# Startup reordering of row loads, weight splits and norm work, and a TensorE path for the first token tile of the final residual sum

A Trainium2 kernel in raw Bass, reviewed for correctness before it was run.

## The reference

~~~python
import math
import jax, jax.numpy as jnp
from jax import lax
import numpy as np
D_MODEL = 2048
BATCH = 1
SEQ = 256
DEPTH = 1
DEC_BATCH = 1
DEC_SEQ = 256
PAST_LEN = 128
HEAD_DIM = 128
NA_HEADS = 8
GQA_Q_HEADS = 8
GQA_KV_HEADS = 2
GRID_W = 64
NA_ROWS_MAX = 8
NA_COLS = 16
NA_QCOL_BLOCK = 16
NA_KCOL_BLOCK = NA_QCOL_BLOCK + NA_COLS
Q_BLOCK = 128
ROPE_THETA = 10000.0
PLE_DIM = 256
D_FF = -(-8 * D_MODEL // (3 * 256)) * 256
RMS_EPS = 1e-6
NEG_INF = -1e30
NA_WIDTH = NA_HEADS * HEAD_DIM
GQA_Q_WIDTH = GQA_Q_HEADS * HEAD_DIM
GQA_KV_WIDTH = GQA_KV_HEADS * HEAD_DIM
IN_COLS = 3 * NA_WIDTH + GQA_Q_WIDTH + 2 * GQA_KV_WIDTH + 2 * D_MODEL
kernel_name = "hybrid_natten_gqa_sandwich_encoder"
def rmsnorm(x, g):
    xf = x.astype(jnp.float32)
    y = xf * lax.rsqrt(jnp.mean(xf * xf, axis=-1, keepdims=True) + RMS_EPS)
    return (y * g.astype(jnp.float32)).astype(x.dtype)
def neighbourhood_attention(q, k, v, rpb):
    B, S, H, Dh = q.shape
    rows = S // GRID_W
    kh = min(NA_ROWS_MAX, rows)
    n_cb = GRID_W // NA_QCOL_BLOCK
    scale = 1.0 / math.sqrt(Dh)
    qc = np.arange(GRID_W).reshape(n_cb, NA_QCOL_BLOCK)
    cs = np.clip(qc - NA_COLS // 2, 0, GRID_W - NA_COLS)
    kc0 = np.clip(np.arange(n_cb) * NA_QCOL_BLOCK - NA_COLS // 2, 0, GRID_W - NA_KCOL_BLOCK)
    kc = kc0[:, None] + np.arange(NA_KCOL_BLOCK)
    col_ok = (kc[:, None, :] >= cs[..., None]) & (kc[:, None, :] < cs[..., None] + NA_COLS)
    dc_idx = np.clip(kc[:, None, :] - qc[..., None], -(NA_COLS - 1), NA_COLS - 1) + NA_COLS - 1
    col_bias = rpb.astype(jnp.float32)[:, :, dc_idx]
    col_ok = jnp.asarray(col_ok)[None, None, :, :, None, :]
    qg = q.reshape(B, rows, n_cb, NA_QCOL_BLOCK, H, Dh)
    kg = k.reshape(B, rows, GRID_W, H, Dh)[:, :, kc]
    vg = v.reshape(B, rows, GRID_W, H, Dh)[:, :, kc]
    def row_step(r):
        rs = jnp.clip(r - kh // 2, 0, rows - kh)
        q_r = lax.dynamic_index_in_dim(qg, r, axis=1, keepdims=False)
        k_r = lax.dynamic_slice_in_dim(kg, rs, kh, axis=1)
        v_r = lax.dynamic_slice_in_dim(vg, rs, kh, axis=1)
        s = jnp.einsum('bjqhd,bijkhd->bhjqik', q_r, k_r,
                       preferred_element_type=jnp.float32) * scale
        dr_idx = rs + jnp.arange(kh) - r + NA_ROWS_MAX - 1
        bias = jnp.take(col_bias, dr_idx, axis=1).transpose(0, 2, 3, 1, 4)
        s = jnp.where(col_ok, s + bias[None], NEG_INF)
        pr = jax.nn.softmax(s, axis=(-2, -1))
        return jnp.einsum('bhjqik,bijkhd->bjqhd', pr.astype(v.dtype), v_r)
    out = lax.map(row_step, jnp.arange(rows))
    return out.transpose(1, 0, 2, 3, 4, 5).reshape(B, S, H * Dh)
def axial_rope(x):
    S = x.shape[1]
    t = jnp.arange(S)
    half = x.shape[-1] // 2
    inv_freq = ROPE_THETA ** (-jnp.arange(0, half, 2, dtype=jnp.float32) / half)
    xf = x.astype(jnp.float32)
    def rot(xs, pos):
        ang = pos.astype(jnp.float32)[:, None] * inv_freq[None, :]
        cos = jnp.concatenate([jnp.cos(ang), jnp.cos(ang)], axis=-1)[None, :, None, :]
        sin = jnp.concatenate([jnp.sin(ang), jnp.sin(ang)], axis=-1)[None, :, None, :]
        x1, x2 = jnp.split(xs, 2, axis=-1)
        return xs * cos + jnp.concatenate([-x2, x1], axis=-1) * sin
    y = jnp.concatenate([rot(xf[..., :half], t // GRID_W), rot(xf[..., half:], t % GRID_W)], axis=-1)
    return y.astype(x.dtype)
def gqa_attention(q, k, v):
    B, S, Hq, Dh = q.shape
    Hkv = k.shape[2]
    G = Hq // Hkv
    nb = S // Q_BLOCK
    scale = 1.0 / math.sqrt(Dh)
    qb = q.reshape(B, nb, Q_BLOCK, Hkv, G, Dh).transpose(1, 0, 2, 3, 4, 5)
    def block(q_blk):
        s = jnp.einsum('bqhgd,bkhd->bhgqk', q_blk, k, preferred_element_type=jnp.float32) * scale
        pr = jax.nn.softmax(s, axis=-1)
        return jnp.einsum('bhgqk,bkhd->bqhgd', pr.astype(v.dtype), v)
    o = lax.map(block, qb)
    return o.transpose(1, 0, 2, 3, 4, 5).reshape(B, S, Hq * Dh)
def encoder_layer(h, p_l, g_pre_mix, w_in, rpb, g_q, g_k, w_branch_a, w_branch_b, w_out,
                  g_post_mix, g_pre_ffn, w_ffn_in, w_ffn_out, g_post_ffn, w_ple, w_ple_gate, g_ple):
    B, S, _ = h.shape
    xn = rmsnorm(h, g_pre_mix)
    proj = xn @ w_in
    offs = np.cumsum([NA_WIDTH, NA_WIDTH, NA_WIDTH, GQA_Q_WIDTH, GQA_KV_WIDTH, GQA_KV_WIDTH, D_MODEL])
    qa, ka, va, qb, kb, vb, gate_a, gate_b = jnp.split(proj, offs, axis=-1)
    qa = qa.reshape(B, S, NA_HEADS, HEAD_DIM)
    ka = ka.reshape(B, S, NA_HEADS, HEAD_DIM)
    va = va.reshape(B, S, NA_HEADS, HEAD_DIM)
    qb = axial_rope(rmsnorm(qb.reshape(B, S, GQA_Q_HEADS, HEAD_DIM), g_q))
    kb = axial_rope(rmsnorm(kb.reshape(B, S, GQA_KV_HEADS, HEAD_DIM), g_k))
    vb = vb.reshape(B, S, GQA_KV_HEADS, HEAD_DIM)
    ya = neighbourhood_attention(qa, ka, va, rpb) @ w_branch_a
    yb = gqa_attention(qb, kb, vb) @ w_branch_b
    mix = (jax.nn.sigmoid(gate_a) * ya + jax.nn.sigmoid(gate_b) * yb) @ w_out
    h = h + rmsnorm(mix, g_post_mix)
    gu = rmsnorm(h, g_pre_ffn) @ w_ffn_in
    g, u = jnp.split(gu, 2, axis=-1)
    h = h + rmsnorm((jax.nn.silu(g) * u) @ w_ffn_out, g_post_ffn)
    e = p_l @ w_ple
    h = h + rmsnorm(jax.nn.sigmoid(h @ w_ple_gate) * e, g_ple)
    return h
def setup_inputs(seed: int = 0) -> dict:
    key = jax.random.key(seed)
    ks = jax.random.split(key, 24)
    f32 = jnp.float32
    def w(k, shape, fan_in):
        return jax.random.normal(k, shape, f32) * fan_in ** -0.5
    def gain(k, shape):
        return 1.0 + 0.1 * jax.random.normal(k, shape, f32)
    return {
        "x_prompt": jax.random.normal(ks[0], (BATCH, SEQ, D_MODEL), f32),
        "x_sample": jax.random.normal(ks[1], (DEC_BATCH, DEC_SEQ, D_MODEL), f32),
        "p_prompt": jax.random.normal(ks[2], (DEPTH, BATCH, SEQ, PLE_DIM), f32),
        "p_sample": jax.random.normal(ks[3], (DEPTH, DEC_BATCH, DEC_SEQ, PLE_DIM), f32),
        "g_pre_mix": gain(ks[4], (DEPTH, D_MODEL)),
        "w_in": w(ks[5], (DEPTH, D_MODEL, IN_COLS), D_MODEL),
        "rpb": 0.1 * jax.random.normal(ks[6], (DEPTH, NA_HEADS, 2 * NA_ROWS_MAX - 1, 2 * NA_COLS - 1), f32),
        "g_q": gain(ks[7], (DEPTH, HEAD_DIM)),
        "g_k": gain(ks[8], (DEPTH, HEAD_DIM)),
        "w_branch_a": w(ks[9], (DEPTH, NA_WIDTH, D_MODEL), NA_WIDTH),
        "w_branch_b": w(ks[10], (DEPTH, GQA_Q_WIDTH, D_MODEL), GQA_Q_WIDTH),
        "w_out": w(ks[11], (DEPTH, D_MODEL, D_MODEL), D_MODEL),
        "g_post_mix": gain(ks[12], (DEPTH, D_MODEL)),
        "g_pre_ffn": gain(ks[13], (DEPTH, D_MODEL)),
        "w_ffn_in": w(ks[14], (DEPTH, D_MODEL, 2 * D_FF), D_MODEL),
        "w_ffn_out": w(ks[15], (DEPTH, D_FF, D_MODEL), D_FF),
        "g_post_ffn": gain(ks[16], (DEPTH, D_MODEL)),
        "w_ple": w(ks[17], (DEPTH, PLE_DIM, D_MODEL), PLE_DIM),
        "w_ple_gate": w(ks[18], (DEPTH, D_MODEL, D_MODEL), D_MODEL),
        "g_ple": gain(ks[19], (DEPTH, D_MODEL)),
    }
def reference(x_prompt, x_sample, p_prompt, p_sample, g_pre_mix, w_in, rpb, g_q, g_k,
              w_branch_a, w_branch_b, w_out, g_post_mix, g_pre_ffn, w_ffn_in, w_ffn_out,
              g_post_ffn, w_ple, w_ple_gate, g_ple):
    h_p = x_prompt
    h_s = x_sample
    for i in range(DEPTH):
        lw = (g_pre_mix[i], w_in[i], rpb[i], g_q[i], g_k[i], w_branch_a[i], w_branch_b[i], w_out[i],
              g_post_mix[i], g_pre_ffn[i], w_ffn_in[i], w_ffn_out[i], g_post_ffn[i],
              w_ple[i], w_ple_gate[i], g_ple[i])
        h_p = encoder_layer(h_p, p_prompt[i], *lw)
        h_s = encoder_layer(h_s, p_sample[i], *lw)
    y_prompt = h_p
    y_sample = h_s
    return (y_prompt, y_sample)
_drawn_inputs = setup_inputs
def setup_inputs(seed=0):
    import zlib
    import numpy as np
    out = dict(_drawn_inputs(seed))
    spreads = {}
    factors = {}
    for name, (base, spread) in spreads.items():
        noise = np.random.default_rng([zlib.crc32(name.encode()), seed]).standard_normal(out[name].shape)
        drawn = base * np.exp(spread * noise) if base else spread * noise
        out[name] = __import__('jax').numpy.asarray(drawn.astype(out[name].dtype))
    for name, factor in factors.items():
        out[name] = (out[name] * factor).astype(out[name].dtype)
    return out
~~~

## The kernel before

This version passed the check below.

Parts that the change does not touch are left out, as marked.

~~~python
from contextlib import ExitStack
import numpy as np
import concourse.bass as bass
from concourse import mybir
F32 = mybir.dt.float32
F32R = mybir.dt.float32r
ALU = mybir.AluOpType
ACT = mybir.ActivationFunctionType
AX_X = mybir.AxisListType.X
P = 128
T = 512
GROUPS = 2
S = T // GROUPS
TT = T // P
D = 2048
KT = D // P
DH = 128
HEADS = 8
KV = 2
PER_KV = HEADS // KV
GRID = 64
NA_COLS = 16
NA_ROWS_MAX = 8
DF = 5632
FT = DF // P
CH = 4
CHUNKS = FT // CH
PLE = 256
EPS = 1e-6
SCALE = DH ** -0.5
NEG = -1e30
HALF = 8
PADC = 128
E_ROWS = 6
T_QA, T_KA, T_VA, T_QB, T_KB, T_VB = 0, HEADS, 2 * HEADS, 3 * HEADS, 4 * HEADS, 4 * HEADS + KV
T_GA = 4 * HEADS + 2 * KV
T_GB = T_GA + KT
HEAD_UNITS = 4
GROUP_UNITS = 2 + PER_KV * HEAD_UNITS
PRODUCTS = 7
GATE_UNITS = 4
GATE_PAIRS = KT - GATE_UNITS
SKIP_GATES = PRODUCTS * GATE_PAIRS // 2
N_ATT = GATE_UNITS + SKIP_GATES
N_GATES = N_ATT + KV * GROUP_UNITS
N_BRANCH = N_GATES + GATE_UNITS
N_OUT = N_BRANCH + KT
N_EMBED_A = N_OUT + KT
N_FFN = N_EMBED_A + 1
IN_UNITS = 2 * CH
PAIRS = FT - CH
H_GATES = 2 * GATE_UNITS
H_SEVEN = 2 * (N_FFN + IN_UNITS) - PRODUCTS * GATE_PAIRS
N_FO = N_FFN + IN_UNITS + PRODUCTS * PAIRS // 2
SKIP = SKIP_GATES + PRODUCTS * PAIRS // 2
FO_CHUNKS = ((0, 12), (12, 12), (24, 12), (36, 8))
N_EMBED_B = N_FO + FT
N_PLE = N_EMBED_B + 1
NORM_FFN_IN = 1 + KV * (1 + PER_KV)
MIX, FFN, PLE_N = range(3)
G_PRE, G_POST, G_FFN, G_PFFN, G_PLE = range(5)
B_SCORE, B_PT, B_NORM, B_MISC = 2, 4, 6, 7
GATE_BANKS = (6, 5, 4, 3)
B_X_NORM = 7
FB = D // T
WIDE_BANKS = (4, 0, 4, 0)
IN_BANKS = (6, 7, 2, 3, 4, 5, 0, 1)
TURN_A_BANKS = (4, 5, 0, 1, 2, 3)
TURN_B_BANKS = (0, 1, 2, 3)
TURN_A_AFTER = (2, 2, 5, 6, 7, 8)
TURN_B_AFTER = (12, 12, 12, 12)
B_H_NORM = 5
D_BANKS = (6, 7) * 8
# ... lines 74 to 85 left out
ATT_TILES = 2 * (GATE_UNITS // 2 + GATE_PAIRS)
END_TILES = ATT_TILES + KV * GROUP_UNITS
BLOCK_ENDS = tuple(plain(n) for n in (*(N_OUT + 4 * f + 3 for f in range(FB)), N_EMBED_B - 1,
# ... lines 89 to 91 left out
OUT_LIST = out_unit_list()
LAG = 5
TURNS_AHEAD = 3
EMBED_BANKS = ((4, 0), (0, 4))
FIRST_LAG = 4
X_PARTS = ((0, 1), (1, 4), (4, 8), (8, 12), (12, 16))
BIAS_PARTS = HEADS * E_ROWS * GRID // T
PRODUCT_FROM = ((0, 0), (1, None), (3, 0), (0, 1), (2, 2), (4, None), (0, 3))
SUM_AT = {1: 1, 3: 2, 4: 3, 6: 4}
LAST_READ = (1, 5, 1, 3, 4, 6, 7)
# ... lines 102 to 125 left out
def build(nc, xT, x_tok, pT, gains, gain_rows, gains_qk, w_in, rpb, w_branch_a, w_branch_b, w_out, w_ffn_in, w_ffn_out,
          w_ple, w_ple_gate, rope_cos, rope_sin, rope_rot, flip, col_mask, ident, y):
    ctx = ExitStack()
    with ctx:
        KB = 1024
        R_X = 16512
        R_Q = R_X + 64 * KB
        R_O = R_Q + 64 * KB
        R_W = R_O + 32 * KB
        R_S = R_W + 40 * KB
# ... lines 136 to 204 left out
        p_hi = at("p_hi", R_Q + 48 * KB, [P, 2, T], F32R)
        p_lo = at("p_lo", R_Q + 52 * KB, [P, 2, T], F32R)
        p_f = at("p_f", R_Q + 56 * KB, [P, 2, T])
        sums_b = at("sums_b", R_O, [P, TT, FB, T])
        resid_b = at("resid_b", R_Q + 16 * KB, [P, TT, FB, T])
        gain_ffn = at("gain_ffn", R_X + 48 * KB, [P, FB, T])
        gain_ple = at("gain_ple", R_Q + 48 * KB, [P, FB, T])
        sig = at("sig", R_Q + 56 * KB, [P, 2, T])
        gated = at("gated", R_Q + 60 * KB, [P, 2, T])
        w_raw = at("w_raw", R_W, [P, 2, HALF, P])
        w_hi = at("w_hi", R_W + 8 * KB, [P, 4, HALF, P], F32R)
        w_lo = at("w_lo", R_W + 24 * KB, [P, 4, HALF, P], F32R)
        w_sum = w_raw[:, 0]
        w_four = (tuple(at(name, R_O + off * KB, [P, HALF, P])[:] for name, off in (
                      ("w_a11_even", 0), ("w_a12_even", 24), ("w_a21_even", 8), ("w_a22_even", 16))),
                  (*(at(name, R_O + off * KB, [P, HALF, P])[:] for name, off in (
                      ("w_a11_odd", 20), ("w_a12_odd", 4), ("w_a21_odd", 28))), w_raw[:, 1]))
        ident_t = at("ident_t", R_S, [P, P])
        ones = at("ones", R_S + 512, [P, P])
# ... lines 224 to 243 left out
        bank = ctx.enter_context(nc.psum_tensor("bank", [P, 8, T], F32))
        gate_dram = nc.dram_tensor("gate_dram", [KT, 2, P, T], F32, kind="Internal")
        embed_dram = nc.dram_tensor("embed_dram", [2, P, TT, T], F32, kind="Internal")
        hid_dram = nc.dram_tensor("hid_dram", [FT, P, 2, T], F32, kind="Internal")
        resid_dram = nc.dram_tensor("resid_dram", [P, TT, FB, T], F32, kind="Internal")
        pad_dram = nc.dram_tensor("pad_dram", [HEADS * (2 * NA_ROWS_MAX - 1), PADC], F32, kind="Internal")
        def sem(name):
            return ctx.enter_context(nc.semaphore(name))
# ... lines 252 to 268 left out
        pad_set = sem("pad_set")
        rpb_landed = sem("rpb_landed")
        pad_stored = sem("pad_stored")
        table_landed = sem("table_landed")
        flipped = sem("flipped")
        bias_read = sem("bias_read")
        x_hi_ready = sem("x_hi_ready")
        x_lo_ready = sem("x_lo_ready")
        first_landed = [sem("first_landed0"), sem("first_landed1")]
        rows_landed = sem("rows_landed")
        rows_squared = sem("rows_squared")
        pair_out = sem("pair_out")
        rstd_ready = sem("rstd_ready")
        norm_summed = sem("norm_summed")
        norm_var = sem("norm_var")
        norm_root = sem("norm_root")
        norm_diag = sem("norm_diag")
        norm_spread = sem("norm_spread")
        qk_sq_ready = sem("qk_sq_ready")
# ... lines 288 to 372 left out
        ffn_read = sem("ffn_read")
        silu_ready = sem("silu_ready")
        hid_ready = sem("hid_ready")
        hid_hi_ready = sem("hid_hi_ready")
        hid_lo_ready = sem("hid_lo_ready")
        summed = sem("summed")
        sig_ready = sem("sig_ready")
        gated_ready = sem("gated_ready")
        y_ready = sem("y_ready")
        y_stored = sem("y_stored")
        wa_v = w_branch_a.rearrange("(k p) n -> p k n", p=P)
        wb_v = w_branch_b.rearrange("(k p) n -> p k n", p=P)
        wo_v = w_out.rearrange("(k p) n -> p k n", p=P)
        wf_v = w_ffn_out.rearrange("(k p) n -> p k n", p=P)
        wp_v = w_ple.rearrange("(k p) n -> p k n", p=P)
        wg_v = w_ple_gate.rearrange("(k p) n -> p k n", p=P)
        x_v = xT.rearrange("(k p) t -> p k t", p=P)
        p_v = pT.rearrange("(k p) t -> p k t", p=P)
        x_tok_v = x_tok.rearrange("(t p) (f c) -> p t f c", p=P, c=T)
# ... lines 392 to 394 left out
        def _(sp):
            def fetch(n, half, src, shape=None):
                sp.wait_ge(lo_ready, 2 * n + half + 1)
                dst = w_raw[:, half] if shape is None else w_raw[:, half].rearrange("p s c -> p (s c)").rearrange(
                    "p (k c) -> p k c", k=shape)
                sp.dma_start(dst, src).then_inc(raw_landed[half], 16)
            def fetch_tile(n, w, tile):
                for half in range(2):
                    sp.wait_ge(lo_ready, 2 * n + half + 1)
                    sp.dma_start(w_raw[:, half].rearrange("p k c -> p (k c)"),
                                 w[bass.ds(tile, 1), half].rearrange("a p c -> p (a c)")).then_inc(raw_landed[half], 16)
            def fetch_pair(w, g, u, p, q, h, free):
                order = (0, 2, 3, 1) if q == 1 and free else (0, 2, 1, 3)
                for kind in order:
# ... lines 409 to 413 left out
                    sp.dma_start(w_four[q % 2][kind].rearrange("p k c -> p (k c)"),
                                 w[bass.ds(tile, 1), half].rearrange("a p c -> p (a c)")).then_inc(
                                     four_landed[q % 2][kind], 16)
            def fetch_x(i):
                first, end = X_PARTS[i]
                sp.dma_start(x_f[:, first:end], x_v[:, first:end]).then_inc(x_landed[i], 16)
            def fetch_rows(t):
                if t >= 2:
                    sp.wait_ge(rows_squared, t - 1)
                sp.dma_start(x_rows[t % 2][:], x_tok_v[:, t]).then_inc(rows_landed, 16)
            for half in range(2):
                fetch_x(2 * half)
                sp.dma_start(w_raw[:, half].rearrange("p k c -> p (k c)"), w_in[0, half]).then_inc(raw_landed[half], 16)
                fetch_x(2 * half + 1)
                sp.dma_start(w_first[:, half].rearrange("p k c -> p (k c)"), w_in[1, half]).then_inc(
                    first_landed[half], 16)
            fetch_x(4)
            fetch_tile(2, w_in, 2)
            fetch_rows(0)
            sp.dma_start(ident_t[:], ident).then_inc(ident_landed, 16)
            sp.wait_ge(rows_landed, 16)
            fetch_rows(1)
            sp.wait_ge(rows_landed, 32)
            fetch_rows(2)
            fetch_tile(3, w_in, 3)
            sp.wait_ge(rows_landed, 48)
            fetch_rows(3)
            def free_of_x(kind):
                sp.wait_ge(nat_d, 4)
            def free_of_x_odd(kind):
                if kind == 3:
                    sp.wait_ge(lo_ready, H_GATES + 2)
                if kind == 1:
                    sp.wait_ge(d_lo_ready, 16)
            for p in range(GATE_PAIRS):
                fetch_pair(w_in, GATE_UNITS + 2 * p, GATE_UNITS + 2 * p + 1, p, p % 4, H_GATES,
                           (free_of_x, free_of_x_odd)[p] if p < 2 else None)
            last_gate_ops = (GATE_PAIRS - 1) * PRODUCTS
            sp.wait_ge(lo_ready, last_gate_ops + (H_GATES + 2))
            for i in range(2):
                sp.dma_start(x_back[i][:], x_v[:, 4 * i:4 * i + 4, S:]).then_inc(x_landed[0], 16)
# ... lines 455 to 512 left out
            for i in range(2, FB * 4):
                fetch_wide(N_OUT + i, wo_v, i % 4, i // 4)
                if i in (4, 6, 8, 10):
                    t = (i - 4) // 2
                    sp.dma_start(resid[:, t], x_tok_v[:, t]).then_inc(resid_landed, 16)
            def fetch_embed(n, first):
                for half in range(2):
# ... lines 520 to 543 left out
            def free_second(kind):
# ... lines 545 to 547 left out
                if kind == 1:
                    sp.wait_ge(turned_d, 16)
            def fetch_ffn(p, q, free):
                fetch_pair(w_ffn_in, p + CH, p + (FT + CH), p + GATE_PAIRS, q, H_SEVEN, free)
            fetch_ffn(0, 0, free_first)
# ... lines 553 to 563 left out
            for j in range(FT):
# ... lines 565 to 581 left out
                if j == 38:
# ... lines 583 to 585 left out
                    for t in range(TT):
                        sp.dma_start(resid_b[:, t], resid_dram.ap()[:, t]).then_inc(resid_back, 16)
                if j == 36:
                    sp.dma_start(p_f[:], p_v).then_inc(p_landed, 16)
# ... lines 590 to 592 left out
                fetch_wide(N_PLE + kq, wg_v, kq, 0)
            sp.wait_ge(unit_done, plain(N_EMBED_B) + 1)
            spread_gain(PLE_N, gain_ple)
            sp.wait_ge(embed_stored, 32)
            sp.wait_ge(h_ready, TT * FB + 2 * TT)
            for f in range(2):
                sp.dma_start(sums_b[:, :, f], embed_dram.ap()[f]).then_inc(embed_landed, 16)
            for i in range(2, FB * 4):
                fetch_wide(N_PLE + i, wg_v, i % 4, i // 4)
            for t in range(TT):
                for i in range(2):
                    sp.wait_ge(y_ready, TT * t + 2 * i + 2)
                    sp.dma_start(y_v[:, t, 2 * i:2 * i + 2], resid_b[:, t, 2 * i:2 * i + 2]).then_inc(y_stored, 16)
            sp.wait_ge(y_stored, 16 * 2 * TT)
        @block.gpsimd
        def _(pool):
            def root(q):
                pool.wait_ge(norm_var, q + 1)
                nc.gpsimd.tensor_tensor(rs[:], var[:], minus_half[:], ALU.pow).then_inc(norm_root, 1)
            nc.gpsimd.memset(rpb_pad[:], 0.0).then_inc(pad_set, 1)
            nc.gpsimd.memset(ones[:], 1.0).then_inc(ones_set, 1)
            nc.gpsimd.memset(minus_half[:], -0.5).then_inc(ones_set, 1)
# ... lines 615 to 628 left out
        def _(act):
            def split_hi(n, par, half, free=True):
                act.wait_ge(raw_landed[half], 16 * plain(n) if not (isinstance(n, int) and n == 0) else 16)
                nc.scalar.copy(w_hi[:, 2 * par + half], w_raw[:, half]).then_inc(hi_ready, 1)
            def next_hi(n, par):
                act.wait_ge(unit_done, plain(n) + 1)
                for half in range(2):
# ... lines 636 to 640 left out
            act.wait_ge(ones_set, 2)
            nc.scalar.copy(psum_p[:, 0], minus_half[:]).then_inc(warmed, 1)
            act.wait_ge(warmed, 1)
            act.wait_ge(gains_landed, 32)
# ... lines 645 to 650 left out
            def first_hi(half):
                act.wait_ge(first_landed[half], 16)
                nc.scalar.copy(w_hi[:, 2 + half], w_first[:, half]).then_inc(hi_ready, 1)
            def scale_x(first, end):
                for k in range(first, end):
                    act.wait_ge(x_lo_ready, k + 1)
                    nc.scalar.activation(x_f[:, k], x_f[:, k], ACT.Identity,
                                         scale=g_t[:, G_PRE, k:k + 1]).then_inc(x_hi_ready, 1)
            def square_rows(t):
                act.wait_ge(rows_landed, 16 * t + 16)
                if t:
                    act.wait_ge(rows_squared, t)
                rows = x_rows[t % 2][:].rearrange("p f c -> p (f c)")
                nc.scalar.activation(rows, rows, ACT.Square, accum_out=ssq_h[:, t:t + 1]).then_inc(rows_squared, 1)
            for half in range(2):
                split_hi(0, 0, half)
                for k in range(HALF * half, HALF * half + FIRST_LAG):
                    x_hi(k)
                first_hi(half)
                for k in range(HALF * half + FIRST_LAG, HALF * half + HALF):
                    x_hi(k)
                if half == 0:
                    act.wait_ge(rpb_landed, 16)
                    act.dma_start(pad_dram.ap(), rpb_pad[:]).then_inc(pad_stored, 16)
            scale_x(0, KT)
            def diff_high(w):
                o, g = divmod(w, 4)
                act.wait_ge(nat_d, o + 1)
                if w == 12:
                    act.wait_ge(unit_done, GATE_UNITS)
                ks = slice(2 * g, 2 * g + 2)
                src = d3_f[g // 2][:, 2 * (g % 2):2 * (g % 2) + 2] if o == 3 else d_f[o][:, ks]
                dst = act_hi[:, ks, S:] if o == 3 else (d1, t2, d2)[o][:, ks, 0]
                nc.scalar.copy(dst, src).then_inc(d_hi_ready, 1)
            def store_first_gate(u):
                act.wait_ge(unit_read, u + 2)
                act.dma_start(gate_dram.ap()[u // 2, u % 2], gate_st[:, u // 2, u % 2]).then_inc(gate_stored[u % 2], 16)
            def product_high(p, q, j, h):
                par, (n_sum, kind) = q % 2, PRODUCT_FROM[j]
                if n_sum:
                    act.wait_ge(w_summed, p * 4 + n_sum)
                else:
                    act.wait_ge(four_landed[par][kind], p * 8 + (16 - 8 * par))
                src = w_sum if kind is None else w_four[par][kind]
                nc.scalar.copy(w_hi[:, (h + PRODUCTS * q + j) % 4], src).then_inc(hi_ready, 1)
            def store_pair(p, slot):
                act.wait_ge(pair_out, p + 1)
                act.dma_start(gate_dram.ap()[p + GATE_UNITS].rearrange("g p t -> p g t"), gate_st[:, slot]).then_inc(
                    gate_stored[slot], 16)
            next_hi(0, 0)
            square_rows(0)
            square_rows(1)
            for w in range(4):
                diff_high(w)
            next_hi(1, 1)
            square_rows(2)
            for w in range(4, 8):
                diff_high(w)
            square_rows(3)
            store_first_gate(0)
            store_first_gate(1)
            act.wait_ge(unit_done, 3)
            product_high(0, 0, 0, H_GATES)
            product_high(0, 0, 1, H_GATES)
            for w in range(8, 12):
                diff_high(w)
            act.wait_ge(unit_done, 4)
            product_high(0, 0, 2, H_GATES)
            product_high(0, 0, 3, H_GATES)
            store_first_gate(2)
            store_first_gate(3)
            for p in range(GATE_PAIRS):
                for j in range(PRODUCTS):
                    act.wait_ge(op_done, p * PRODUCTS + j + 1)
                    if j == 0:
                        nc.scalar.copy(first_product[:], bank[:, 0, 0:S]).then_inc(first_kept, 1)
                    p4, j4 = p + (j + 4) // PRODUCTS, (j + 4) % PRODUCTS
                    if p4 < GATE_PAIRS:
# ... lines 729 to 740 left out
            act.wait_ge(const_landed, 48)
            nc.scalar.copy(rot_t[:], rot_f[:]).then_inc(rot_ready, 1)
            def head_norm_inputs(n, g):
                act.wait_ge(unit_read, plain(n) + 2)
# ... lines 745 to 747 left out
            def rope_high(e, dst):
                act.wait_ge(rope_done, e + 1)
                nc.scalar.copy(dst[:], rope_c[:]).then_inc(rope_hi_ready, 1)
            def na_high(n, dst):
                act.wait_ge(unit_read, plain(n) + 2)
                nc.scalar.copy(dst[:], qkv_f[:]).then_inc(na_hi_ready, 1)
            def exps(ready, value, src, which, scale, done):
                act.wait_ge(ready, value)
# ... lines 756 to 759 left out
            def evacuate_pT(ready, value, done):
                act.wait_ge(ready, value)
                for g in range(GROUPS):
                    nc.scalar.copy(probs_T_hi[:, g].rearrange("p a b -> p (a b)"), bank[:, B_PT + g]).then_inc(done, 1)
            def store_gate(n, slot, m, which):
                act.wait_ge(unit_read, plain(n) + 2)
                act.dma_start(gate_dram.ap()[m, which], gate_out[:, slot]).then_inc(gate_stored[slot], 16)
            scores = bank[:, B_SCORE:B_SCORE + 2].rearrange("p g (q s) -> p (g q) s", q=2)
            def turned_values(hd):
                act.wait_ge(va_turned, hd + 1)
                nc.scalar.copy(va_tok_hi[:].rearrange("p a b -> p (a b)"), bank[:, B_NORM]).then_inc(va_hi_ready, 1)
            def group_values(j):
                act.wait_ge(vb_turned, j + 1)
                nc.scalar.copy(vb_tok_hi[:].rearrange("p a b -> p (a b)"), bank[:, B_PT]).then_inc(vb_hi_ready, 1)
            def head(j, r, first=False):
                n = r * HEAD_UNITS + (N_ATT + j * GROUP_UNITS + 2)
# ... lines 776 to 815 left out
            for k in range(KT):
                nc.scalar.copy(head_hi[:, k], head_f[:, k]).then_inc(head_hi_ready, 1)
            act.wait_ge(unit_done, plain(N_GATES + 3) + 1)
            store_gate(N_GATES + 3, 1, 3, 1)
# ... lines 820 to 838 left out
            for fb in range(FB):
                for kq in range(4):
                    n = N_OUT + 4 * fb + kq
                    if kq == 3 and fb == FB - 1:
                        act.wait_ge(p_landed, 16)
                        nc.scalar.copy(p_hi[:], p_f[:]).then_inc(p_hi_ready, 1)
                        square_banks(fb)
                        next_hi(n, n % 2)
# ... lines 847 to 850 left out
            def embed_tile(which, part, t):
                nc.scalar.copy(embed[:, part, t], bank[:, EMBED_BANKS[which][part] + t]).then_inc(embed_read, 1)
            def embed_first(which):
                act.wait_ge(embed_half, which + 1)
# ... lines 855 to 900 left out
            def d_high(w):
# ... lines 902 to 907 left out
                dst = act_hi[:, 2 * g:2 * g + 2, S:] if o == 3 else (d1, t2, d2)[o][:, 2 * g:2 * g + 2, 0]
                nc.scalar.copy(dst, bank[:, D_BANKS[w]].rearrange("p (k t) -> p k t", k=2)).then_inc(d_hi_ready, 1)
            for i in range(CH):
                n = N_FFN + 2 * i
# ... lines 912 to 937 left out
                if i >= 2:
                    act.wait_ge(hid_stored[i % 2], (i // 2) * 16)
                nc.scalar.copy(hid_st[:, i % 2, 0], hid_f[:]).then_inc(hid_hi_ready, 1)
                if i == 1:
                    for w in range(5, 8):
                        d_high(w)
            def seven(p0, first=False, last=False):
                for q in range(4):
                    p = p0 + q
                    f = p0 + (CH + q)
                    for j in range(PRODUCTS):
                        act.wait_ge(op_done, p * PRODUCTS + (GATE_PAIRS * PRODUCTS + j + 1))
                        if j == 0:
                            nc.scalar.copy(first_product[:], bank[:, 0, 0:S]).then_inc(first_kept, 1)
                        q4, j4 = q + (j + 4) // PRODUCTS, (j + 4) % PRODUCTS
                        if not (last and q4 == 4):
# ... lines 954 to 964 left out
                    act.wait_ge(hid_stored[q % 2], p0 * 8 + (32 + 16 * (q // 2)))
                    nc.scalar.copy(hid_st[:, q % 2, 0], gu[:].rearrange("p a t -> p (a t)")).then_inc(hid_hi_ready, 1)
            seven(0, first=True)
            with act.Fori(1, PAIRS // 4 - 1) as r:
# ... lines 969 to 971 left out
            for j, (c, _, _, fb, kq) in enumerate(OUT_LIST):
# ... lines 973 to 979 left out
                if j == 38:
                    act.wait_ge(p_landed, 32)
                    nc.scalar.copy(p_hi[:], p_f[:]).then_inc(p_hi_ready, 1)
            for t in range(TT):
                act.wait_ge(summed, TT * (FB - 1) + t + 1)
# ... lines 985 to 998 left out
            def sigmoid(fb, t):
                wait_block(act, FB + 1 + fb, t)
                if TT * fb + t >= 2:
                    act.wait_ge(gated_ready, TT * fb + t - 1)
                nc.scalar.activation(sig[:, t % 2], bank[:, WIDE_BANKS[fb] + t], ACT.Sigmoid).then_inc(sig_ready, 1)
            def square_gated(fb, t):
                act.wait_ge(gated_ready, TT * fb + t + 1)
# ... lines 1006 to 1008 left out
                for kq in range(4):
                    n = N_PLE + 4 * fb + kq
                    if N_PLE + 3 <= n < N_PLE + 4 * FB - 2:
                        next_hi(n, n % 2)
                sigmoid(fb, 0)
                for t in range(1, TT):
                    sigmoid(fb, t)
                    square_gated(fb, t - 1)
                square_gated(fb, TT - 1)
        @block.vector
        def _(dve):
            def split_lo(n, par, half):
                dve.wait_ge(hi_ready, 2 * n + half + 1)
                nc.vector.tensor_tensor(w_lo[:, 2 * par + half], w_raw[:, half],
                                        w_hi[:, 2 * par + half].bitcast(F32), ALU.subtract).then_inc(lo_ready, 1)
            def next_lo(n, par):
                for half in range(2):
                    split_lo(n + 2, par, half)
            def mean_square(q, width, src_bank):
# ... lines 1028 to 1068 left out
            def difference(o):
# ... lines 1070 to 1083 left out
                ins.then_inc(nat_d, 1)
            def diff_low(w):
                o, g = divmod(w, 4)
                dve.wait_ge(d_hi_ready, w + 1)
# ... lines 1088 to 1094 left out
            def first_gate(u):
                dve.wait_ge(unit_done, u + 1)
                nc.vector.tensor_tensor(gate_st[:, u // 2, u % 2], bank[:, GATE_BANKS[u]], rstd[:],
                                        ALU.mult).then_inc(unit_read, 1)
            def product_low(p, q, j, h):
                par, (_, kind) = q % 2, PRODUCT_FROM[j]
                src = w_sum if kind is None else w_four[par][kind]
                slot = (h + PRODUCTS * q + j) % 4
                dve.wait_ge(hi_ready, p * PRODUCTS + (h + j + 1))
                nc.vector.tensor_tensor(w_lo[:, slot], src, w_hi[:, slot].bitcast(F32), ALU.subtract).then_inc(lo_ready, 1)
            def weight_sum(p, q, i, h):
                par = q % 2
                a11, a12, a21, a22 = w_four[par]
# ... lines 1108 to 1124 left out
                    dve.wait_ge(four_landed[par][1], landed)
                    dst, x, y = w_sum, a11, a12
                nc.vector.tensor_tensor(dst, x, y, ALU.add).then_inc(w_summed, 1)
            def product(j):
                return bank[:, j, 0:S]
            def combine(dst, x, y):
                return nc.vector.tensor_tensor(dst, x, y, ALU.add).then_inc(combined, 1)
            difference(0)
            split_lo(2, 0, 0)
            difference(1)
            split_lo(2, 0, 1)
            dve.wait_ge(pad_stored, 16)
            difference(2)
            difference(3)
            split_lo(3, 1, 0)
            for w in range(4):
                diff_low(w)
            split_lo(3, 1, 1)
            dve.wait_ge(rows_squared, TT)
            nc.vector.tensor_scalar(var[:], ssq_h[:], 1.0 / D, EPS, ALU.mult, ALU.add).then_inc(norm_var, 1)
            for w in range(4, 6):
                diff_low(w)
            dve.wait_ge(ident_landed, 16)
            diagonal(0, True)
            for w in range(6, 8):
                diff_low(w)
            dve.wait_ge(norm_spread, 1)
            nc.vector.tensor_copy(rstd[:], bank[:, B_X_NORM]).then_inc(rstd_ready, 1)
            dve.wait_ge(rstd_ready, 1)
            first_gate(0)
            first_gate(1)
            first_gate(2)
            weight_sum(0, 0, 1, H_GATES)
            product_low(0, 0, 0, H_GATES)
            weight_sum(0, 0, 2, H_GATES)
            weight_sum(0, 0, 3, H_GATES)
            product_low(0, 0, 1, H_GATES)
            for w in range(8, 12):
                diff_low(w)
            first_gate(3)
            product_low(0, 0, 2, H_GATES)
            product_low(0, 0, 3, H_GATES)
            weight_sum(0, 0, 4, H_GATES)
            def rows_out(src, p, which, sign=None):
                dst = gate_st[:, p % 2, which]
                flat = src[:].rearrange("p a t -> p (a t)")
# ... lines 1171 to 1267 left out
            def head(j, r, first=False):
# ... lines 1269 to 1297 left out
                dve.wait_ge(top_b, hd + 1)
                nc.vector.tensor_scalar(neg_top[:, 0], top[:, 0], -SCALE, None, ALU.mult).then_inc(neg_top_b, 1)
                na_low(hd * 2 + 2, qa_hi, qa_lo)
                normalise(exp_b, hd + 1, 0, inv_b, probs_b)
# ... lines 1302 to 1643 left out
            residual(1, TURN_B_BANKS, {3: (N_PLE + 1, 0), 4: (N_PLE + 1, 1), 8: (N_PLE + 2, None),
                                       12: (N_PLE + 3, None), 15: (N_PLE + 4, None)})
            dve.wait_ge(gain_landed[PLE_N], 16)
            dve.wait_ge(embed_landed, 32)
            dve.wait_ge(embed_read, 4 * TT)
            def gate_block(fb, t):
                i = TT * fb + t
                dve.wait_ge(sig_ready, i + 1)
                if i >= 2:
                    dve.wait_ge(squared, 2 * TT * FB + i - 1)
# ... lines 1654 to 1658 left out
            for fb in range(FB):
                for kq in range(4):
                    n = N_PLE + 4 * fb + kq
                    if N_PLE + 3 <= n < N_PLE + 4 * FB - 2:
                        next_lo(n, n % 2)
                for t in range(TT):
                    gate_block(fb, t)
                    if fb == FB - 1 and t:
                        token_var(PLE_N, t - 1, t, 2 * TT * FB + TT * fb + t, 2 + t)
                    if fb == FB - 1 and t > 1:
                        dve.wait_ge(nat_root, 2 + t - 1)
                        for f in range(FB):
                            add_resid(PLE_N, t - 2, f, y_ready)
            token_var(PLE_N, TT - 1, TT, 3 * TT * FB, 2 + TT)
            dve.wait_ge(gained, 3 * TT * FB)
            for t in (TT - 2, TT - 1):
                dve.wait_ge(nat_root, 2 + t + 1)
                for f in range(FB):
                    add_resid(PLE_N, t, f, y_ready)
        @block.tensor
        def _(pe):
            def unit(n, par, terms, fillers=0, gate=None, hooks=None, free=True,
                     half_sem=None):
                if free:
                    pe.wait_ge(unit_read, plain(n) - fillers)
# ... lines 1684 to 1697 left out
                last.then_inc(unit_done, 1)
            def tall(b):
                return [(b, act_hi[:, k], act_lo[:, k], k == 0, k == KT - 1) for k in range(KT)]
            def sum_tokens(src, b):
# ... lines 1702 to 1704 left out
                last.then_inc(norm_summed, 1)
            def spread(q, b):
                pe.wait_ge(norm_diag, q + 1)
                nc.tensor.matmul(bank[:, b], ones[:], diag[:].rearrange("p a b -> p (a b)"), start=True,
                                 stop=True).then_inc(norm_spread, 1)
            def turn_values(src, b, done):
                for t in range(TT):
# ... lines 1712 to 1740 left out
            def sum_and_rotate(e):
# ... lines 1742 to 1744 left out
                nc.tensor.matmul(bank[:, B_MISC], rot_t[:], qk_hi[:], start=True, stop=False)
                nc.tensor.matmul(bank[:, B_MISC], rot_t[:], qk_lo[:], start=False, stop=True).then_inc(qk_rotated, 1)
            def flip_bias(first, end):
                flat = bias_flipped[:].rearrange("p h e c -> p (h e c)")
                for i in range(first, end):
                    nc.tensor.matmul(bank[:, B_SCORE + i % 4], flip_t[:], flat[:, i * T:(i + 1) * T], start=True,
                                     stop=True).then_inc(flipped, 1)
            def turn_group_values(j):
                pe.wait_ge(unit_read, GATE_UNITS + j * GROUP_UNITS + 3)
# ... lines 1754 to 1819 left out
                    if u == 0:
                        pe.wait_ge(x_lo_ready, k + 1)
                    nc.tensor.matmul(bank[:, b], w_hi[:, slot, sub], act_hi[:, idx], start=idx == 0, stop=False)
                    nc.tensor.matmul(bank[:, b], w_hi[:, slot, sub], act_lo[:, idx], start=False, stop=False)
                    last = nc.tensor.matmul(bank[:, b], w_lo[:, slot, sub], act_hi[:, idx], start=False,
                                            stop=idx == KT - 1)
                    if idx == KT - 1:
                        last.then_inc(unit_done, 1)
            unit(2, 0, tall(GATE_BANKS[2]), free=False)
            unit(3, 1, tall(GATE_BANKS[3]), free=False, hooks={6: lambda: spread(0, B_X_NORM)})
            def moving(j, k):
                if j in (1, 2, 4):
                    tile = {1: d1, 2: t2, 4: d2}[j]
                    return tile[:, k, 0], tile[:, k, 1]
                kk, ts = {0: (k, slice(0, S)), 3: (HALF + k, slice(0, S)), 5: (HALF + k, slice(S, T)),
                          6: (k, slice(S, T))}[j]
                return act_hi[:, kk, ts], act_lo[:, kk, ts]
            def half_product(p, q, j, h):
                pe.wait_ge(lo_ready, p * PRODUCTS + (h + j + 3))
# ... lines 1839 to 1915 left out
            def end_block(last, t):
                last.then_inc(block_done if t < TT - 1 else unit_done, 1)
            def wide_unit(n, base, kq, gate=None, before=None, free=None):
                par = n % 2
                if kq < 3 or gate:
# ... lines 1921 to 1945 left out
            for fb in range(FB):
# ... lines 1947 to 1950 left out
                for kq in range(4):
                    wide_unit(N_OUT + 4 * fb + kq, WIDE_BANKS[fb], kq,
                              gate=(lambda k: pe.wait_ge(mix_lo_ready, k + 1)) if fb == 0 else None)
            def embed_unit(n, halves, turns):
                for half, (base, free) in enumerate(halves):
# ... lines 1956 to 2080 left out
            pe.wait_ge(p_lo_ready, 2)
            embed_unit(N_EMBED_B, ((0, lambda: pe.wait_ge(summed, 3 * TT)), (4, lambda: pe.wait_ge(summed, 4 * TT))),
                       {5 + k: (lambda k=k: turn(1, k, TURN_B_BANKS, TURN_B_AFTER)) for k in range(3)})
            ahead = len(TURN_B_BANKS) - 1
# ... lines 2085 to 2087 left out
            for fb in range(FB):
                if fb > 1:
                    pe.wait_ge(sig_ready, TT * (fb - 1))
                for kq in range(4):
                    if fb:
                        wide_unit(N_PLE + 4 * fb + kq, WIDE_BANKS[fb], kq)
                    else:
                        wide_unit(N_PLE + kq, WIDE_BANKS[0], kq, before=turn_ahead,
                                  gate=lambda k: pe.wait_ge(resid_lo_ready, KT + k + 1),
                                  free=lambda t: pe.wait_ge(embed_read, 3 * TT + t + 1))
def kernel(x_prompt, x_sample, p_prompt, p_sample, g_pre_mix, w_in, rpb, g_q, g_k, w_branch_a, w_branch_b,
           w_out, g_post_mix, g_pre_ffn, w_ffn_in, w_ffn_out, g_post_ffn, w_ple, w_ple_gate, g_ple):
    import concourse.bacc as bacc
    from concourse.bass_utils import run_bass_kernel_spmd
    def lay(a):
        return np.ascontiguousarray(a)
    def tall_tiles(w):
        return lay(w.reshape(2, HALF, P, -1, P).transpose(3, 0, 2, 1, 4).reshape(-1, 2, P, HALF * P))
    def column(g):
        return np.asarray(g)[0].reshape(KT, P).T
# ... lines 2108 to 2126 left out
    aps = {name: nc.dram_tensor(name, a.shape, mybir.dt.from_np(a.dtype), kind="ExternalInput").ap()
           for name, a in feeds.items()}
    aps["y"] = nc.dram_tensor("y", (T, D), F32, kind="ExternalOutput").ap()
# ... lines 2130 to 2133 left out
~~~

## The change

The change shortens both ends of the kernel. At the start, the row loads get one semaphore per buffer so that two can be in flight. Weight splits, differences, squares and the first Winograd weight sum and product are reordered so that TensorE gets its operands sooner. At the end, token tile 0 of `resid + rs * sums` moves off VectorE: TensorE adds an identity product and a product with a diagonal of `rs` in PSUM banks 4 to 7, ScalarE copies the result back, and the stores go out in the order the pieces become ready.

~~~diff
--- before.py
+++ after.py
@@ -210,8 +210,9 @@
         gain_ffn = at("gain_ffn", R_X + 48 * KB, [P, FB, T])
         gain_ple = at("gain_ple", R_Q + 48 * KB, [P, FB, T])
         sig = at("sig", R_Q + 56 * KB, [P, 2, T])
         gated = at("gated", R_Q + 60 * KB, [P, 2, T])
+        rs_diag = at("rs_diag", R_S + 1024, [P, P])
         w_raw = at("w_raw", R_W, [P, 2, HALF, P])
         w_hi = at("w_hi", R_W + 8 * KB, [P, 4, HALF, P], F32R)
         w_lo = at("w_lo", R_W + 24 * KB, [P, 4, HALF, P], F32R)
         w_sum = w_raw[:, 0]
@@ -274,9 +275,9 @@
         bias_read = sem("bias_read")
         x_hi_ready = sem("x_hi_ready")
         x_lo_ready = sem("x_lo_ready")
         first_landed = [sem("first_landed0"), sem("first_landed1")]
-        rows_landed = sem("rows_landed")
+        rows_landed = [sem("rows_landed0"), sem("rows_landed1")]
         rows_squared = sem("rows_squared")
         pair_out = sem("pair_out")
         rstd_ready = sem("rstd_ready")
         norm_summed = sem("norm_summed")
@@ -378,8 +379,11 @@
         summed = sem("summed")
         sig_ready = sem("sig_ready")
         gated_ready = sem("gated_ready")
         y_ready = sem("y_ready")
+        diag_ready = sem("diag_ready")
+        y_in_bank = sem("y_in_bank")
+        y_copied = sem("y_copied")
         y_stored = sem("y_stored")
         wa_v = w_branch_a.rearrange("(k p) n -> p k n", p=P)
         wb_v = w_branch_b.rearrange("(k p) n -> p k n", p=P)
         wo_v = w_out.rearrange("(k p) n -> p k n", p=P)
@@ -419,9 +423,9 @@
                 sp.dma_start(x_f[:, first:end], x_v[:, first:end]).then_inc(x_landed[i], 16)
             def fetch_rows(t):
                 if t >= 2:
                     sp.wait_ge(rows_squared, t - 1)
-                sp.dma_start(x_rows[t % 2][:], x_tok_v[:, t]).then_inc(rows_landed, 16)
+                sp.dma_start(x_rows[t % 2][:], x_tok_v[:, t]).then_inc(rows_landed[t % 2], 16)
             for half in range(2):
                 fetch_x(2 * half)
                 sp.dma_start(w_raw[:, half].rearrange("p k c -> p (k c)"), w_in[0, half]).then_inc(raw_landed[half], 16)
                 fetch_x(2 * half + 1)
@@ -429,15 +433,12 @@
                     first_landed[half], 16)
             fetch_x(4)
             fetch_tile(2, w_in, 2)
             fetch_rows(0)
+            fetch_rows(1)
             sp.dma_start(ident_t[:], ident).then_inc(ident_landed, 16)
-            sp.wait_ge(rows_landed, 16)
-            fetch_rows(1)
-            sp.wait_ge(rows_landed, 32)
+            fetch_tile(3, w_in, 3)
             fetch_rows(2)
-            fetch_tile(3, w_in, 3)
-            sp.wait_ge(rows_landed, 48)
             fetch_rows(3)
             def free_of_x(kind):
                 sp.wait_ge(nat_d, 4)
             def free_of_x_odd(kind):
@@ -598,12 +599,14 @@
             for f in range(2):
                 sp.dma_start(sums_b[:, :, f], embed_dram.ap()[f]).then_inc(embed_landed, 16)
             for i in range(2, FB * 4):
                 fetch_wide(N_PLE + i, wg_v, i % 4, i // 4)
-            for t in range(TT):
-                for i in range(2):
-                    sp.wait_ge(y_ready, TT * t + 2 * i + 2)
-                    sp.dma_start(y_v[:, t, 2 * i:2 * i + 2], resid_b[:, t, 2 * i:2 * i + 2]).then_inc(y_stored, 16)
+            for t, i in ((1, 0), (0, 0), (1, 1), (2, 0), (0, 1), (2, 1), (3, 0), (3, 1)):
+                if t:
+                    sp.wait_ge(y_ready, TT * (t - 1) + 2 * i + 2)
+                else:
+                    sp.wait_ge(y_copied, 2 * i + 2)
+                sp.dma_start(y_v[:, t, 2 * i:2 * i + 2], resid_b[:, t, 2 * i:2 * i + 2]).then_inc(y_stored, 16)
             sp.wait_ge(y_stored, 16 * 2 * TT)
         @block.gpsimd
         def _(pool):
             def root(q):
@@ -656,9 +659,9 @@
                     act.wait_ge(x_lo_ready, k + 1)
                     nc.scalar.activation(x_f[:, k], x_f[:, k], ACT.Identity,
                                          scale=g_t[:, G_PRE, k:k + 1]).then_inc(x_hi_ready, 1)
             def square_rows(t):
-                act.wait_ge(rows_landed, 16 * t + 16)
+                act.wait_ge(rows_landed[t % 2], 16 * (t // 2) + 16)
                 if t:
                     act.wait_ge(rows_squared, t)
                 rows = x_rows[t % 2][:].rearrange("p f c -> p (f c)")
                 nc.scalar.activation(rows, rows, ACT.Square, accum_out=ssq_h[:, t:t + 1]).then_inc(rows_squared, 1)
@@ -671,9 +674,11 @@
                     x_hi(k)
                 if half == 0:
                     act.wait_ge(rpb_landed, 16)
                     act.dma_start(pad_dram.ap(), rpb_pad[:]).then_inc(pad_stored, 16)
-            scale_x(0, KT)
+            scale_x(0, 12)
+            next_hi(0, 0)
+            scale_x(12, KT)
             def diff_high(w):
                 o, g = divmod(w, 4)
                 act.wait_ge(nat_d, o + 1)
                 if w == 12:
@@ -696,23 +701,22 @@
             def store_pair(p, slot):
                 act.wait_ge(pair_out, p + 1)
                 act.dma_start(gate_dram.ap()[p + GATE_UNITS].rearrange("g p t -> p g t"), gate_st[:, slot]).then_inc(
                     gate_stored[slot], 16)
-            next_hi(0, 0)
             square_rows(0)
-            square_rows(1)
             for w in range(4):
                 diff_high(w)
             next_hi(1, 1)
-            square_rows(2)
+            square_rows(1)
             for w in range(4, 8):
                 diff_high(w)
+            square_rows(2)
             square_rows(3)
-            store_first_gate(0)
-            store_first_gate(1)
             act.wait_ge(unit_done, 3)
             product_high(0, 0, 0, H_GATES)
             product_high(0, 0, 1, H_GATES)
+            store_first_gate(0)
+            store_first_gate(1)
             for w in range(8, 12):
                 diff_high(w)
             act.wait_ge(unit_done, 4)
             product_high(0, 0, 2, H_GATES)
@@ -1014,8 +1018,11 @@
                 for t in range(1, TT):
                     sigmoid(fb, t)
                     square_gated(fb, t - 1)
                 square_gated(fb, TT - 1)
+            for f in range(FB):
+                act.wait_ge(y_in_bank, f + 1)
+                nc.scalar.copy(resid_b[:, 0, f], bank[:, TT + f]).then_inc(y_copied, 1)
         @block.vector
         def _(dve):
             def split_lo(n, par, half):
                 dve.wait_ge(hi_ready, 2 * n + half + 1)
@@ -1130,33 +1137,31 @@
             def combine(dst, x, y):
                 return nc.vector.tensor_tensor(dst, x, y, ALU.add).then_inc(combined, 1)
             difference(0)
             split_lo(2, 0, 0)
+            split_lo(2, 0, 1)
             difference(1)
-            split_lo(2, 0, 1)
             dve.wait_ge(pad_stored, 16)
             difference(2)
             difference(3)
             split_lo(3, 1, 0)
             for w in range(4):
                 diff_low(w)
             split_lo(3, 1, 1)
+            for w in range(4, 8):
+                diff_low(w)
             dve.wait_ge(rows_squared, TT)
             nc.vector.tensor_scalar(var[:], ssq_h[:], 1.0 / D, EPS, ALU.mult, ALU.add).then_inc(norm_var, 1)
-            for w in range(4, 6):
-                diff_low(w)
+            weight_sum(0, 0, 1, H_GATES)
             dve.wait_ge(ident_landed, 16)
             diagonal(0, True)
-            for w in range(6, 8):
-                diff_low(w)
+            product_low(0, 0, 0, H_GATES)
             dve.wait_ge(norm_spread, 1)
             nc.vector.tensor_copy(rstd[:], bank[:, B_X_NORM]).then_inc(rstd_ready, 1)
             dve.wait_ge(rstd_ready, 1)
             first_gate(0)
             first_gate(1)
             first_gate(2)
-            weight_sum(0, 0, 1, H_GATES)
-            product_low(0, 0, 0, H_GATES)
             weight_sum(0, 0, 2, H_GATES)
             weight_sum(0, 0, 3, H_GATES)
             product_low(0, 0, 1, H_GATES)
             for w in range(8, 12):
@@ -1666,13 +1671,17 @@
                     if fb == FB - 1 and t:
                         token_var(PLE_N, t - 1, t, 2 * TT * FB + TT * fb + t, 2 + t)
                     if fb == FB - 1 and t > 1:
                         dve.wait_ge(nat_root, 2 + t - 1)
-                        for f in range(FB):
-                            add_resid(PLE_N, t - 2, f, y_ready)
+                        if t == 3:
+                            for f in range(FB):
+                                add_resid(PLE_N, 1, f, y_ready)
+                        if t == 2:
+                            nc.vector.tensor_scalar(rs_diag[:], ident_t[:], rs_t[:, PLE_N, 0:1], None,
+                                                    ALU.mult).then_inc(diag_ready, 1)
             token_var(PLE_N, TT - 1, TT, 3 * TT * FB, 2 + TT)
             dve.wait_ge(gained, 3 * TT * FB)
-            for t in (TT - 2, TT - 1):
+            for t in range(2, TT):
                 dve.wait_ge(nat_root, 2 + t + 1)
                 for f in range(FB):
                     add_resid(PLE_N, t, f, y_ready)
         @block.tensor
@@ -1825,9 +1834,9 @@
                                             stop=idx == KT - 1)
                     if idx == KT - 1:
                         last.then_inc(unit_done, 1)
             unit(2, 0, tall(GATE_BANKS[2]), free=False)
-            unit(3, 1, tall(GATE_BANKS[3]), free=False, hooks={6: lambda: spread(0, B_X_NORM)})
+            unit(3, 1, tall(GATE_BANKS[3]), free=False, hooks={KT - 3: lambda: spread(0, B_X_NORM)})
             def moving(j, k):
                 if j in (1, 2, 4):
                     tile = {1: d1, 2: t2, 4: d2}[j]
                     return tile[:, k, 0], tile[:, k, 1]
@@ -2094,8 +2103,14 @@
                     else:
                         wide_unit(N_PLE + kq, WIDE_BANKS[0], kq, before=turn_ahead,
                                   gate=lambda k: pe.wait_ge(resid_lo_ready, KT + k + 1),
                                   free=lambda t: pe.wait_ge(embed_read, 3 * TT + t + 1))
+            pe.wait_ge(sig_ready, 3 * TT)
+            pe.wait_ge(diag_ready, 1)
+            for f in range(FB):
+                nc.tensor.matmul(bank[:, TT + f], ident_t[:], resid_b[:, 0, f], start=True, stop=False)
+                nc.tensor.matmul(bank[:, TT + f], rs_diag[:], sums_b[:, 0, f], start=False,
+                                 stop=True).then_inc(y_in_bank, 1)
 def kernel(x_prompt, x_sample, p_prompt, p_sample, g_pre_mix, w_in, rpb, g_q, g_k, w_branch_a, w_branch_b,
            w_out, g_post_mix, g_pre_ffn, w_ffn_in, w_ffn_out, g_post_ffn, w_ple, w_ple_gate, g_ple):
     import concourse.bacc as bacc
     from concourse.bass_utils import run_bass_kernel_spmd
~~~

## The check

The check is the build for the chip, then a run in the instruction-level simulator with its race detector on. The run must end, and the outputs must be finite and agree with the reference within bounds. The ways it can end:

A. it passes
B. a data race: two accesses to the same memory (SBUF, PSUM or DRAM) that nothing orders, a PSUM bank conflict among them
C. a semaphore race: a wait that different increments can meet, or an increment or clear that is not ordered with a wait and can change what the wait sees
D. deadlock or hang: instructions wait on each other for ever, whether the build finds the cycle, the simulator stops, or the run times out
E. NaN or inf turns up in an output or on the way
F. wrong values: finite, but they differ from the reference by more than the check allows
G. a read of memory that was never written or still holds another tile's data, or an access out of bounds
H. the build refuses the kernel: no space, an operand or instruction that the hardware rules do not allow, or a check of the builder such as low-precision accumulation
I. the chip stops the program with an error

## The review, before the run

**Row loads.** `rows_landed[t % 2]` gets 16 from rows 0 and 1, then 32 from rows 2 and 3. `square_rows` waits for `16 * (t // 2) + 16`, which is 16, 16, 32, 32. `fetch_rows(2)` is issued after `rows_squared >= 1` and `fetch_rows(3)` after `>= 2`. The second DMA on each semaphore, and the reuse of its buffer, therefore follow the square that consumed the first. Loading rows 1 early loses no ordering against an engine, since the removed waits only saw other row DMAs.

**Startup cycles.**
- `next_hi(0, 0)` inside `scale_x` needs `unit_done >= 1`. Unit 0 needs `x_lo_ready` and the first four splits, not the scaled `x_f`.
- Its raw tile needs `lo_ready` 5 and 6, reached before `difference(0)`.
- `fetch_tile(3)` needs 7 and 8, given by the two `split_lo(2, ...)`. These need only `next_hi(0, 0)`.
- `square_rows(1)` sits behind `next_hi(1, 1)`, whose tile SP now issues before `fetch_rows(2)`.
- VectorE reaches `rows_squared >= TT` after `diff_low(7)`. ScalarE has issued `diff_high(7)` before `square_rows(2)`. No cycle.

**Early product.** `weight_sum(0, 0, 1)` needs pair 0, which SP fetches after `nat_d >= 4` and `rows_squared >= 2`. Both hold by then. `product_low(0, 0, 0)` needs `hi_ready >= 9`, hence `unit_done >= 3`; unit 2 runs with `free=False`, so no gate read is needed. Slots 0 and 1 are free after unit 2, and slots 2 and 3 still wait for `unit_done` 4. ScalarE's second product needs `w_summed >= 1`, now given before the norm wait. `store_first_gate` comes later, but unit 3 does not depend on it.

**Spread hook.** Index `KT - 3` is 13 of 16, so it fires. It waits for `norm_diag`, which `diagonal` gives before VectorE waits on `norm_spread`. Bank 7 is not unit 3's bank 3. Only products 0 and 1, in banks 0 and 1, get their low halves before the last gate read. Products into banks 3 to 6 have theirs after those reads.

**Final banks.** `WIDE_BANKS` puts fb=2 in banks 4 to 7 and fb=3 in 0 to 3. `pe.wait_ge(sig_ready, 3 * TT)` means 12, so every sigmoid of fb 0 to 2 has finished reading. `diag_ready` also follows `gate_block(3, 2)`, which waits for `squared >= 45`. All squares of fb=2 are therefore done, even if they used those banks as scratch.

**Final operands.** `rs_diag` is written after `nat_root >= 3`, which is token 0's root. By then token 0's gated sums in `sums_b` precede `token_var(PLE_N, 0, ...)` on VectorE. Nothing writes `sums_b[:, 0]` or `resid_b[:, 0]` again until ScalarE's copy, which waits for `y_in_bank >= f + 1` on the second matmul. The product is `sum_k ident[k,m] * rs[k] * sums[k,n]`, which gives `rs[m] * sums[m,n]`. Operands are plain F32 of width 512, one bank per f, with start and stop paired.

**Counts.** `y_ready` now totals 12, for tokens 1, 2, 3 in that order. SP waits 2, 4, 6, 8, 10, 12. `y_copied` waits are 2 and 4 of 4. Eight stores give 128, the final wait. `add_resid` for token 1 follows `nat_root >= 4`; tokens 2 and 3 follow 5, 6 and `gained` 48.

**Least trusted.** Two address questions rest on lines not shown. `rs_diag` at `R_S + 1024` must lie on something dead by the last block. A [P, P] constant such as the rotation matrix would fit; `minus_half` or the token statistics would not. Also, `diff_high(4..7)` now precedes `square_rows(2)`. If `x_rows[0]` shared space with `t2`, the new order would race. Nothing visible shows such an overlap, and first-phase writes of differences into `d_f` already run beside the row loads. Numerics look safe: identity and diagonal products in F32.

Chances: A 0.78, B 0.10, C 0.02, D 0.03, E 0.01, F 0.03, G 0.01, H 0.02, I 0.00.

Forecast: A

## The result

The version passed the check. It also gave the right result on a Trainium2 chip.

## Which parts matter

Each of these was run through the same check:

- the change without its part at lines 1670 to 2098 (from `for f in range(FB):`) of the kernel before: failed with a data race ("RaceCondition: Single-core race (core 0) / WRITE(resid_b_125) without proper synchronization with prior op READ(resid_b_125) that updates y_stored to 16, but this WRITE only waited on y_stored >= 0. The prior op is SDMA packets on HWDGE queue of SP (qSPDynamicHW) engines 0,1,2,3,4,5,6,7,8,9,10,11,12,13,14,15 (#576 on engine 0). / Prior Instruction I-1244 :  SP DMACopy wait:S[y_ready]>=2 out=[dt.float32@y_set+262144:[[2048, 128], [1, 1024]]] in=[dt.float32@resid_b_125_set+2048:[[8192, 128], [1, 1024]]] queue=qSPDynamicHW mode=Copy oob_is_err=True cce_op=A")

## Why

**What the partial run decides.** With the part at lines 1670 to 2098 left out, VectorE falls back to the old order, token 0 first, while SP keeps the new stores. SP's first store is `(1, 0)` and waits for `y_ready >= 2`. In the old order those two counts come from token 0. The report's offsets fit: `y_set+262144` is 128 x 2048, token tile 1, and `resid_b_125_set+2048` is 4 x 512, the same tile. SP reads token 1 before VectorE has added to it, and the later write has waited only on `y_stored >= 0`. So a `y_ready` count means a token only through VectorE's order.

**Store counts.** In the full change `y_ready` is given by `add_resid(PLE_N, 1, f, y_ready)` and then by `for t in range(2, TT)`, so it counts tokens 1, 2, 3, four each. The waits `TT * (t - 1) + 2 * i + 2` are 2, 4, 6, 8, 10, 12. Token 0 has its own count: four `y_copied` against waits 2 and 4. Eight stores give 128, the final wait.

**Token 0.** `resid_b[:, 0, f]` is read by the first matmul of f. ScalarE overwrites it after `act.wait_ge(y_in_bank, f + 1)`, and that increment sits on the second matmul of f. Put on the first matmul, it would let the copy read a bank still being added to (not run). PE reads `rs_diag` after `pe.wait_ge(diag_ready, 1)`, and VectorE writes it after `nat_root` 3, the same wait that token 0's addition had before.

**Banks 4 to 7.** The fb = 2 gate products lie there. `pe.wait_ge(sig_ready, 3 * TT)` is 12, the last sigmoid of fb = 2. A wait of 8 would not cover those sigmoids by itself (not run). ScalarE's copies read bank `TT + f` while PE may be writing a later bank, so they do not share one.

**Row loads.** Rows 0 and 1 are now in flight together, each on its own semaphore. The second load on each semaphore follows `rows_squared >= t - 1`, and the square behind that count waited for the first load. With one shared semaphore, a count of 16 could mix both loads. The Trainium skill, "DMA: Bandwidth & Descriptors", describes that case and asks for one semaphore per in-flight slot (not run).

**Startup order.** `product_low(0, 0, 0)` needs `hi_ready` 9, behind `unit_done` 3, and unit 2 does not need the norm. `diagonal(0, True)` comes earlier on VectorE, so unit 3's `spread` hook can finish. Consider `product_low(0, 0, 2)` moved ahead of `diagonal`. It would wait for `hi_ready` 11, which ScalarE gives after `unit_done` 4. Unit 3 would stand in `spread` waiting for `norm_diag`, which VectorE gives only later: a hang (not run).

**Buffers of the early work.** Product 0 uses slot 0, freed by unit 2, and bank 0, which is in no entry of `GATE_BANKS`. `w_sum` is `w_raw[:, 0]`, tile 3's first half. `split_lo(3, 1, 0)`, the later of its two readers, gives `lo_ready` 9, for which `weight_sum(0, 0, 1)` waits.

**Not settled.** What lies at `R_S + 1024` and beside `x_rows`, and what orders the last writes of `sums_b[:, 0]`, rests on lines left out. The full pass shows that the detector found no conflict there, not which line prevents it. The range left out also encloses the moved hook `KT - 3`; the result does not say whether that line was reverted. No run isolates the startup changes.

## On a chip

The result states that this version gave the right result on a Trainium2 chip, so neither the F32 diagonal products nor the new overlap spoiled the result of that run. One run does not cover every timing: the Trainium skill, "PSUM — Partial Sum Buffer", says that two engines on one bank and quadrant at once raise an error, and in the new tail the waits on `sig_ready`, `diag_ready` and `y_in_bank` are the visible lines that keep PE and ScalarE apart in banks 4 to 7.

## The review in hindsight

The forecast was right. The step that carries most is the count: "`y_ready` now totals 12, for tokens 1, 2, 3 in that order", set against waits of 2 to 12. The partial run broke that pairing, among other things, and the race it reported lies there. The bank check, `sig_ready` 12 and `squared >= 45`, and the walk through VectorE, ScalarE and SP at startup also hold when recounted.

There are two small flaws. "By then token 0's gated sums in `sums_b` precede `token_var(PLE_N, 0, ...)` on VectorE" is stated as a fact, though the lines that write `sums_b` in `gate_block` are left out. It belonged with the address questions under least trust. The early `weight_sum` was checked for landed data and slots but not for the alias `w_sum = w_raw[:, 0]`, which is visible. The wait for the `lo_ready` count of `split_lo(3, 1, 0)` makes it safe, but the review should have said so.

Naming `rs_diag` and `x_rows` as unproved addresses was fair; the full pass showed no conflict there.

## What to carry to other kernels

When a change reorders a producer whose semaphore is a plain count, recompute for every consumer which piece each count now stands for; the run with the producer side left out raced although each wait looked reasonable. When two DMAs are allowed in flight together, give each buffer its own semaphore, as the Trainium skill's "DMA: Bandwidth & Descriptors" advises. When work moves to another engine, list the old readers and writers of its banks and check that the waits cover the last of them on each engine.
